# A change to a kernel

A Trainium2 kernel in raw Bass. Each change is traced through the code before it is run; then its result is given, and at the end why.

## The inputs

From the reference program:

~~~python
D_MODEL = 1024
BATCH = 1
SEQ = 1024
DEPTH = 1
DEC_BATCH = 8
DEC_SEQ = 16
PAST_LEN = 512
CHUNK = 64
Q_BLOCK = 128
EPS = 1e-6
D_FF = 2816
MLA_HEADS = 8
Q_LORA = 384
KV_LORA = 256
NOPE_DIM = 64
ROPE_DIM = 32
MLA_V_DIM = 64
ROPE_THETA = 10000.0
FOX_HEADS = 8
FOX_HEAD_DIM = 64
FOX_W = FOX_HEADS * FOX_HEAD_DIM
MIX_W = MLA_HEADS * MLA_V_DIM + FOX_W
IN_COLS = Q_LORA + KV_LORA + ROPE_DIM + 3 * FOX_W + FOX_HEADS
kernel_name = "mla_fox_macaron_streaming_step"
_drawn_inputs = setup_inputs
def setup_inputs(seed: int = 0) -> dict:
    key = jax.random.key(seed)
    ks = jax.random.split(key, 32)
    f32 = jnp.float32
    def nrm(k, shape, scale=1.0):
        return jax.random.normal(k, shape, f32) * scale
    def gain(k, n):
        return 1.0 + 0.02 * jax.random.normal(k, (DEPTH, n), f32)
    return {
        "x_prompt": nrm(ks[0], (BATCH, SEQ, D_MODEL)),
        "x_sample": nrm(ks[1], (DEC_BATCH, DEC_SEQ, D_MODEL)),
        "cache_mla_ckv": nrm(ks[2], (DEPTH, DEC_BATCH, PAST_LEN, KV_LORA)),
        "cache_mla_krope": nrm(ks[3], (DEPTH, DEC_BATCH, PAST_LEN, ROPE_DIM)),
        "cache_fox_k": nrm(ks[4], (DEPTH, DEC_BATCH, PAST_LEN, FOX_HEADS, FOX_HEAD_DIM)),
        "cache_fox_v": nrm(ks[5], (DEPTH, DEC_BATCH, PAST_LEN, FOX_HEADS, FOX_HEAD_DIM)),
        "cache_fox_logf": jax.nn.log_sigmoid(3.0 + nrm(ks[6], (DEPTH, DEC_BATCH, PAST_LEN, FOX_HEADS))),
        "g_ffn1_pre": gain(ks[7], D_MODEL),
        "g_ffn1_post": gain(ks[8], D_MODEL),
        "w_ffn1_gu": nrm(ks[9], (DEPTH, D_MODEL, 2 * D_FF), D_MODEL ** -0.5),
        "w_ffn1_down": nrm(ks[10], (DEPTH, D_FF, D_MODEL), D_FF ** -0.5),
        "g_mix_pre": gain(ks[11], D_MODEL),
        "g_mix_post": gain(ks[12], D_MODEL),
        "w_in": nrm(ks[13], (DEPTH, D_MODEL, IN_COLS), D_MODEL ** -0.5),
        "b_forget": 3.0 + 0.1 * nrm(ks[14], (DEPTH, FOX_HEADS)),
        "g_q_latent": gain(ks[15], Q_LORA),
        "w_q_up": nrm(ks[16], (DEPTH, Q_LORA, MLA_HEADS * (NOPE_DIM + ROPE_DIM)), Q_LORA ** -0.5),
        "g_kv_latent": gain(ks[17], KV_LORA),
        "w_kv_up": nrm(ks[18], (DEPTH, KV_LORA, MLA_HEADS * (NOPE_DIM + MLA_V_DIM)), KV_LORA ** -0.5),
        "w_out": nrm(ks[19], (DEPTH, MIX_W, D_MODEL), MIX_W ** -0.5),
        "g_ffn2_pre": gain(ks[20], D_MODEL),
        "g_ffn2_post": gain(ks[21], D_MODEL),
        "w_ffn2_gu": nrm(ks[22], (DEPTH, D_MODEL, 2 * D_FF), D_MODEL ** -0.5),
        "w_ffn2_down": nrm(ks[23], (DEPTH, D_FF, D_MODEL), D_FF ** -0.5),
    }
def setup_inputs(seed=0):
    import zlib
    import numpy as np
    out = dict(_drawn_inputs(seed))
    spreads = {}
    factors = {'g_ffn1_pre': 3.283,
     'g_ffn1_post': 4.945,
     'g_mix_post': 11.92,
     'g_q_latent': 8.0,
     'g_kv_latent': 3.02,
     'g_ffn2_pre': 21.505,
     'g_ffn2_post': 34.792,
     'cache_fox_logf': 4.089}
    for name, (base, spread) in spreads.items():
        noise = np.random.default_rng([zlib.crc32(name.encode()), seed]).standard_normal(out[name].shape)
        drawn = base * np.exp(spread * noise) if base else spread * noise
        out[name] = __import__('jax').numpy.asarray(drawn.astype(out[name].dtype))
    for name, factor in factors.items():
        out[name] = (out[name] * factor).astype(out[name].dtype)
    return out
~~~

## The kernel

This version passes the check below. Parts that the changes do not touch are left out, as marked.

~~~python
import numpy as np
import concourse.bass as bass
from concourse import mybir
from contextlib import ExitStack
F32, F32R, BF16 = mybir.dt.float32, mybir.dt.float32r, mybir.dt.bfloat16
ACT, ALU, AX = mybir.ActivationFunctionType, mybir.AluOpType, mybir.AxisListType
P = 128
D = 1024
KD = D // P
SEQ, DECB, DECT, PAST = 1024, 8, 16, 512
T = SEQ + DECB * DECT
TT = T // P
PT = SEQ // P
# ... lines 14 to 30 left out
    def sb(self, name, shape, dt=F32):
        return self.ctx.enter_context(self.nc.sbuf_tensor(f"{self.tag}_{name}", shape, dt))
    def ps(self, name, shape, dt=F32):
        return self.ctx.enter_context(self.nc.psum_tensor(f"{self.tag}_{name}", shape, dt))
    def sem(self, name):
        self.sems.append(self.ctx.enter_context(self.nc.semaphore(f"{self.tag}_{name}")))
        return self.sems[-1]
# ... lines 38 to 47 left out
        self.nc, self.tag, self.at, self.end = nc, tag, start, start + size
# ... lines 49 to 54 left out
class Boundary:
    def __init__(self, k, name, acc, acc_ready, ident, post, pre, buffers, flips, turned, groups=(TT,), order=tuple(range(TT))):
        self.acc, self.acc_ready, self.ident, self.turned = acc, acc_ready, ident, turned
        self.post, self.pre, self.flips = post, pre, flips
# ... lines 59 to 61 left out
        self.at = []
# ... lines 63 to 72 left out
        self.by_dve = 0 if pre is not None else 2
        self.summed, self.stored, self.flipped, self.hi_ok, self.lo_ok = [k.sem(f"{name}_{n}") for n in ("summed", "stored", "flipped", "hi_ok", "lo_ok")]
# ... lines 75 to 88 left out
    def load_and_store(self, sp, end=TT, start=0):
# ... lines 90 to 121 left out
    def act(self, act, s):
        self.act_norm(act, s)
        if self.pre is not None and self.tile(s, self.lag + 1) is not None:
# ... lines 125 to 133 left out
    def dve_norm(self, dve, s, low=None):
# ... lines 135 to 143 left out
        for m, t in self.stages(s):
# ... lines 145 to 149 left out
            dst = self.normed_rows[t % 2] if m else self.row(t)
# ... lines 151 to 173 left out
QL, KVL, ROPE, NOPE, VD = 384, 256, 32, 64, 64
H = 8
FW = H * 64
# ... lines 177 to 180 left out
QC, KC = QL // P, KVL // P
# ... lines 182 to 184 left out
        at = 0
# ... lines 186 to 201 left out
        self.both = [(cq, QL, gq_bc[:, :]), (ckv, KVL, gkv_bc[:, :])]
# ... lines 203 to 205 left out
class InputProjection:
# ... lines 207 to 209 left out
    R = 3
# ... lines 211 to 213 left out
        self.xT_hi, self.xT_lo, self.fox_rows, self.cq, self.ckv, self.gate = xT_hi, xT_lo, fox_rows, cq, ckv, gate
        self.w_at = [first_in] + [[k.sem(f"in_w_at{n}{h}") for h in range(2)] for n in range(1, self.NG)]
        self.hi_ok, self.lo_ok, self.piece_used, self.tile_ok, self.taken = [k.sem(f"in_{n}") for n in ("hi_ok", "lo_ok", "piece_used", "tile_ok", "taken")]
# ... lines 217 to 219 left out
    def load_latent(self, sp, m):
# ... lines 221 to 225 left out
        raw, hi, lo, source = self.latent.weights[m]
        sp.dma_start(raw, source).then_inc(self.raw_in, 16)
    def latent_high(self, act, m):
        raw, hi, lo, source = self.latent.weights[m]
        act.wait_ge(self.raw_in, 16 * (len(self.latent.consts) + m + 1))
        act.activation(hi, raw, ACT.Copy).then_inc(self.wide_hi, 1)
    def latent_low(self, dve, m):
        raw, hi, lo, source = self.latent.weights[m]
# ... lines 234 to 236 left out
        t, at = self.order[j], self.latent
        act.wait_ge(self.taken, (self.NG - 1) * TT + j + 1)
        for m, (rows, w, gain) in enumerate(at.both):
# ... lines 240 to 245 left out
        t, at = self.order[j], self.latent
        dve.wait_ge(self.squared, 2 * j + 2)
        for m, (rows, w, gain) in enumerate(at.both):
# ... lines 249 to 254 left out
        for m, (rows, w, gain) in enumerate(at.both):
# ... lines 256 to 368 left out
def feed_forward(nc, tag, ident, acc, acc_at, xT_hi, xT_lo, folded, a_rows, s_rows, t_rows, w_gu, w_down, gu_raw, gu_in, rows_of, entry_pre, exit_post, exit_pre, load_next, follow):
    with Tools(nc, tag) as k:
# ... lines 371 to 393 left out
        bank = k.ps("bank", [P, 8, HALF])
# ... lines 395 to 400 left out
        dn_hi_ok, a_hi_ok, dn_lo_ok, a_lo_ok, eaten, down_ready, taken = [
# ... lines 402 to 421 left out
        if rows_of:
            near = region("near", FFN_AT + KD * 2 * P * 4, KD * 2 * P * 4)
            rows = [near.take("row3", [P, D])[:, :]]
            entry_gain = near.take("entry_gain", [P, D])[:, :]
            last = region("last", slot_at + 7 * 4096 + 6912 + 2304 + 4608, 3 * D * 4)
            rows = [last.take(f"row{n}", [P, D])[:, :] for n in range(3)] + rows
# ... lines 428 to 431 left out
            entry_gain_in, squared, mean_ok, root_ok, rstd_ok, normed, flipped, turned_ok = [
# ... lines 433 to 453 left out
        after = follow(k, lambda j: bank[:, (3, 0, 4)[j % 3], :]) if follow is not None else None
        with k.block() as block:
            @block.sync
            def _(sp):
# ... lines 458 to 460 left out
                def store(at):
                    sp.wait_ge(prod_ok, at.count(4, 4))
                    src = a_st[at.b][:, :].rearrange("p (h n) -> p h n", h=2)
                    dst = a_rows[bass.ds(at.count(P, 0), P), :]
# ... lines 465 to 477 left out
                def down(n):
# ... lines 479 to 488 left out
                    rows = i * P
# ... lines 490 to 723 left out
            def _(dve):
# ... lines 725 to 760 left out
                def product(at, c, half):
                    col = half * TH + c * CW[0]
                    if c == 0 and half == 1 and not (isinstance(at.i, int) and at.count(1, 0) < 2):
                        dve.wait_ge(s_stored, at.like(64, 0))
                    if half:
                        dve.wait_ge(up2_ok, at.count(2, c + 1))
                        dve.wait_ge(silu2_ok, at.count(2, c + 1))
                    else:
                        dve.wait_ge(read[P_24], at.count(2, c + 1))
                        dve.wait_ge(silu1_ok, at.count(2, c + 1))
                    up, gate = (u4, gate2) if half else (u2, gate1)
                    dve.tensor_tensor(a_st[at.b][:, col:col + CW[c]], up[c][:, :], gate[c][:, :], ALU.mult).then_inc(prod_ok, 1)
# ... lines 773 to 949 left out
            def _(pe):
                def product(at, n, c, ready):
                    ready(n, c)
                    for kk in range(KH):
                        last = split_product(pe, place_of(n, c), w_hi[n][:, kk, :], w_lo[n][:, kk, :],
                                             folded.moving(folded.hi[n], c, kk), folded.moving(folded.lo[n], c, kk), kk == 0, kk == KH - 1)
                    last.then_inc(made[n], 1)
                def weights_ready(at):
                    def ready(n, c):
# ... lines 959 to 1062 left out
def latents(nc, tag, ident, cq, ckv, gate, latent, b_forget, cos_sin, q_rows, kv_rows, region, krope, logf, ckv_out, krope_out, logf_out):
    R = 3
    HQ = H * QW // 2
    with Tools(nc, tag) as k:
# ... lines 1067 to 1074 left out
        flip = k.ps("flip", [P, 4, HALF])
        prod = k.ps("prod", [P, 4, HALF])
        consts_in, flipped, hi_ok, lo_ok, made, taken, rotated, roped = [
# ... lines 1078 to 1081 left out
        both = ((cq, QL, cqT_hi, cqT_lo, QC), (ckv, KVL, ckvT_hi, ckvT_lo, KC))
# ... lines 1083 to 1193 left out
KROWS = NM + PT
# ... lines 1195 to 1208 left out
def prompt_attention(nc, tag, ident, ident_bf, mask_bf, spin_cols, kdim, scale, loaded, load_count, stage_head, stage_ops, v_of, o_rows, o_at, load_next, stacked=False):
    with Tools(nc, tag) as k:
# ... lines 1211 to 1232 left out
        staged = k.sem("staged")
# ... lines 1234 to 1240 left out
        s_ready = k.sem("s_ready")
# ... lines 1242 to 1255 left out
        with k.block() as block:
# ... lines 1257 to 1322 left out
            def _(dve):
                def preparation(n, b, step):
                    for r in PREP_AT.get(step, ()):
                        _, hi, lo = prep_parts(b, r)
                        dve.wait_ge(prep_hi, n * PREP + (r + 1))
                        rows = 64 if stacked else kdim
# ... lines 1329 to 1356 left out
                def clear(b):
                    if stacked:
                        return clear_stacked(b)
                    for x in (qT_hi, qT_lo, kT_lo, kT_hi):
                        rows = slice(kdim // 32 * 32, KROWS)
# ... lines 1362 to 1469 left out
def mla_prompt(nc, ident, ident_bf, mask_bf, spin_cols, q_rows, kv_rows, krope, o_rows, load_next):
    def stage(pool, n, q_st, k_st, done):
        pool.tensor_copy(q_st[:, :, :], q_rows[:, 0:PT, bass.ds(n * QW, QW)]).then_inc(done, 1)
        pool.tensor_copy(k_st[:, :, 0:NOPE], kv_rows[:, :, bass.ds(n * (NOPE + VD), NOPE)]).then_inc(done, 1)
# ... lines 1474 to 1477 left out
def load_fox_rows(sp, fox_rows, rows, loaded):
    for n in range(3):
        sp.dma_start(rows[n][:, :, :], fox_rows[n, 0:SEQ, :].rearrange("(t p) n -> p t n", p=P)).then_inc(loaded, 16)
def fox_prompt(nc, ident, ident_bf, mask_bf, spin_cols, tri, ones, logf, rows, loaded, o_rows, load_next):
    scale = 64 ** -0.5
    with Tools(nc, "decay") as k:
        q_decay = k.sb("q_decay", [P, PT, H, 2])
        k_decay = k.sb("k_decay", [P, PT, H, 2])
        with Tools(nc, "cumsum") as c:
            within = c.ps("within", [P, PT, H])
            totals = c.ps("totals", [P, PT, H])
            cum = c.sb("cum", [P, PT, H])
            cum_hi = c.sb("cum_hi", [P, PT, H], F32R)
            cum_lo = c.sb("cum_lo", [P, PT, H])
            before = c.sb("before", [P, PT, H])
            summed, step = c.sem("summed"), c.sem("step")
            with k.block() as block:
# ... lines 1495 to 1500 left out
                def _(dve):
# ... lines 1502 to 1507 left out
                    dve.tensor_tensor(cum[:, :, :], within[:, :, :], before[:, :, :], ALU.add).then_inc(step, 1)
                    dve.wait_ge(step, PT + 1)
                    dve.tensor_copy(cum_hi[:, :, :], cum[:, :, :]).then_inc(step, 1)
                    dve.wait_ge(step, PT + 2)
                    dve.tensor_tensor(cum_lo[:, :, :], cum[:, :, :], plain(cum_hi[:, :, :]), ALU.subtract).then_inc(step, 1)
# ... lines 1513 to 1516 left out
        def stage(pool, n, q_st, k_st, done):
            pool.tensor_copy(q_st[:, :, 0:64], rows[0][:, :, bass.ds(n * 64, 64)]).then_inc(done, 1)
            pool.tensor_copy(q_st[:, :, 72:74].unsqueeze(2), q_decay[:, :, bass.ds(n, 1), :]).then_inc(done, 1)
            pool.memset(q_st[:, :, 74:76], 1 / scale).then_inc(done, 1)
            pool.tensor_copy(k_st[:, :, 0:64], rows[1][:, :, bass.ds(n * 64, 64)]).then_inc(done, 1)
            pool.memset(k_st[:, :, 72:74], 1.0).then_inc(done, 1)
            pool.tensor_copy(k_st[:, :, 74:76].unsqueeze(2), k_decay[:, :, bass.ds(n, 1), :]).then_inc(done, 1)
# ... lines 1524 to 1526 left out
NEW = DECT
CK = PAST // P
KEYS = PAST + NEW
PAIR = 2 * NEW
BH = DECB * H
assert BH == 64 and H * NEW == P and PAST % 64 == 0 and NEW <= 64
def load_setup_rows(sp, cache_logf, fox_rows, ckv_out, krope_out, w_kv_up, logf_out, s, rows_in):
    tail = slice(SEQ, T)
    for dst, src in ((s["logs_in"][:, :, :, :], cache_logf.rearrange("b (p r) h -> p b r h", r=CK)), (s["fq"][:, :], fox_rows[0, tail, :]),
# ... lines 1536 to 1538 left out
        sp.dma_start(dst, src).then_inc(rows_in, 16)
def load_keys(sp, at, kr, fk, cache_krope, cache_fk, loaded):
    for dst, src in ((kr, cache_krope), (fk, cache_fk)):
        sp.dma_start(dst[:, :, :], cache_rows(src, at)).then_inc(loaded, 16)
def cache_rows(src, at):
    return src[at, :, :].rearrange("b (p r) n -> p (b r) n", r=CK)
def sample_setup(nc, ident, q_sample, select, rows_in, load_first_keys, s):
    with Tools(nc, "setup") as k:
        logs_r = k.sb("logs_r", [P, CK, DECB, H])
        logs = k.sb("logs", [BH, KEYS])
        ones = k.sb("ones", [BH, KEYS])
        cum = k.sb("cum", [BH, KEYS])
        logs_in, new_logs, fq, fk, cn, kn = [s[n] for n in ("logs_in", "new_logs", "fq", "fk", "cn", "kn")]
# ... lines 1552 to 1558 stand in the diff
            def _(sp):
# ... lines 1560 to 1566 stand in the diff
                pool.memset(ones[:, :], 1.0).then_inc(ready, 1)
            @block.tensor
            def _(pe):
                pe.wait_ge(rows_in, 112)
                pe.wait_ge(regrouped, 1)
                for r in range(CK):
                    last = pe.transpose(flip[0:BH, 0, r * P:r * P + P], logs_r[:, r, :, :].rearrange("p b h -> p (b h)"), ident[:, :])
                last.then_inc(flipped, 1)
                for n, rows in ((1, fq), (2, fk)):
                    for c in range(4):
                        last = pe.transpose(flip[:, n, c * P:c * P + P], rows[:, c * P:c * P + P], ident[:, :])
                    last.then_inc(flipped, 1)
# ... lines 1579 to 1581 left out
                pe.transpose(flip[0:BH, 3, KVL + P:KVL + P + NEW], new_logs[:, :, :].rearrange("t b h -> t (b h)"), ident[0:NEW, 0:NEW]).then_inc(flipped, 1)
                heads = q_sample[:, :].rearrange("p (h n) -> p h n", n=QW)
                for n in range(4, 8):
                    pe.wait_ge(moved, n - 3)
# ... lines 1586 to 1591 left out
                    last.then_inc(flipped, 1)
                for n in range(8, 12):
                    pe.wait_ge(moved, n - 3)
# ... lines 1595 to 1597 left out
                    last.then_inc(flipped, 1)
                for n in range(12, 16):
                    pe.wait_ge(moved, 12 if n == 12 else n - 3)
# ... lines 1601 to 1604 left out
                    last.then_inc(flipped, 1)
            @block.vector
            def _(dve):
                dve.wait_ge(rows_in, 112)
                dve.tensor_copy(logs_r[:, :, :, :].rearrange("p r b h -> p b r h"), logs_in[:, :, :, :]).then_inc(regrouped, 1)
                dve.wait_ge(flipped, 1)
                dve.tensor_copy(logs[:, 0:PAST].rearrange("q (p r) -> q r p", r=CK), flip[0:BH, 0, :].rearrange("q (r p) -> q r p", r=CK)).then_inc(moved, 1)
                dve.wait_ge(flipped, 2)
                dve.wait_ge(ready, 1)
                for j in range(2):
                    for c in range(4):
                        src = flip[64 * j:64 * j + 64, 1, c * P:c * P + P].rearrange("p (b t) -> p b t", t=NEW)
                        last = dve.tensor_scalar(s["qbd"][64 * j:64 * j + 64, c, :, j * NEW:(j + 1) * NEW], src, 64 ** -0.5, None, ALU.mult)
                last.then_inc(moved, 1)
                dve.wait_ge(flipped, 3)
                dve.tensor_copy(s["knT"][:, :, :], flip[:, 2, :].rearrange("p (c n) -> p c n", c=4)).then_inc(moved, 1)
                dve.wait_ge(flipped, 4)
                dve.tensor_copy(s["cnT"][:, :, :], flip[:, 3, 0:KVL].rearrange("p (c n) -> p c n", c=KC))
                dve.tensor_copy(s["krnT"][:, :], flip[0:ROPE, 3, KVL:KVL + P])
                dve.tensor_copy(logs[:, PAST:KEYS], flip[0:BH, 3, KVL + P:KVL + P + NEW]).then_inc(moved, 1)
                for n in range(4, 8):
                    dve.wait_ge(flipped, n + 1)
                    hs = slice(n % 2 * 4, n % 2 * 4 + 4)
# ... lines 1628 to 1634 stand in the diff
                for n in range(12, 16):
                    dve.wait_ge(flipped, n + 1)
                    c, hs = (n - 12) // 2, slice(n % 2 * 4, n % 2 * 4 + 4)
                    dve.tensor_copy(s["qcT"][:, c, :, hs, :].rearrange("p b h t -> p h b t"), flip[:, n % 4, :].rearrange("p (h b t) -> p h b t", h=4, t=NEW)).then_inc(moved, 1)
                dve.wait_ge(ready, 2)
# ... lines 1640 to 1646 stand in the diff
                dve.wait_ge(sel_at, 32)
                grid = sel_high.rearrange("q b (h t) -> q (b h) t", t=NEW)
                dve.tensor_tensor(grid, grid, s["l_new"][BH:P, :].unsqueeze(1).broadcast_to([BH, BH, NEW]), ALU.mult)
def sample_attention(nc, ident, ident_bf, mask_bf, pair_pick, s, cache_ckv, cache_krope, cache_fk, cache_fv, fox_rows, ckv_out, o_rows, prompt_rows, prompt_loaded, keys_in):
    with Tools(nc, "dec") as k:
        ckv_in, kr, fk = [[s[f"{n}{b}"] for b in range(2)] for n in ("ckv_in", "kr", "fk")]
        ckv = [k.sb(f"ckv{b}", [P, CK, KVL]) for b in range(2)]
        fv = [s["fv0"], s["fv1"]]
# ... lines 1655 to 1664 stand in the diff
        p_sb = [k.sb(f"p_sb{m}", [P, KEYS]) for m in range(2)]
        pT = [k.sb(f"pT{m}", [P, CK, P]) for m in range(2)]
        pTn = [k.sb(f"pTn{m}", [NEW, P]) for m in range(2)]
        nmax, total, inverse = [k.sb(n, [P, 2, 2]) for n in ("nmax", "total", "inverse")]
        head_scale = k.sb("head_scale", [P, 2, 2])
        folded = k.sb("folded", [P, 64])
        o_mla = k.sb("o_mla", [P, DECB, KVL])
        o_fox = k.sb("o_fox", [P, DECB, 64])
        flip = k.ps("flip", [P, 2, HALF])
        scores = k.ps("scores", [P, 3 * HALF])
        mla_at, fox_at = 0, 3 * HALF - KEYS
        pT_ps = k.ps("pT_ps", [P, 2, HALF])
        o_ps = k.ps("o_ps", [P, HALF])
        out_bank = [pT_ps[:, 0, :], o_ps[:, :]]
        span = [scores[:, mla_at:mla_at + KEYS], scores[:, fox_at:fox_at + KEYS]]
        cached_part = [span[0][:, 0:PAST], span[1][:, NEW:KEYS]]
        new_part = [span[0][:, PAST:KEYS], span[1][:, 0:NEW]]
        p_cached = [p_sb[0][:, 0:PAST], p_sb[1][:, NEW:KEYS]]
        p_new = [p_sb[0][:, PAST:KEYS], p_sb[1][:, 0:NEW]]
        pTn_ps = [scores[0:NEW, HALF + (m + 1) * P:HALF + (m + 2) * P] for m in range(2)]
        values_in = [k.sem(f"values_in{b}") for b in range(2)]
# ... lines 1686 to 1704 stand in the diff
                def values(i, b):
                    sp.wait_ge(pv_ok, i * 4 + (2 * b + 2))
                    sp.dma_start(fv[b][:, :, :], cache_rows(cache_fv, bass.ds(i * 2 + b, 1))).then_inc(values_in[b], 16)
                    new = bass.ds(i * (2 * NEW) + (b * NEW + SEQ), NEW)
                    sp.dma_start(cn[b][:, :], ckv_out[new, :]).then_inc(values_in[b], 16)
                    sp.dma_start(vn[b][:, :], fox_rows[2, new, :]).then_inc(values_in[b], 16)
                with sp.Fori(0, DECB // 2 - 1) as i:
                    for b in range(2):
                        values(i, b)
                        sp.wait_ge(flip_ready, i * (2 * FLIPS) + (2 * FLIPS + (b + 1) * FLIPS))
                        load_keys(sp, bass.ds(i * 2 + (b + 2), 1), kr[b], fk[b], cache_krope, cache_fk, keys_in[b])
                        sp.wait_ge(kept, i * 2 + (b + 3))
                        sp.dma_start(ckv_in[b][:, :, :], cache_rows(cache_ckv, bass.ds(i * 2 + (b + 2), 1))).then_inc(keys_in[b], 16)
                for b in range(2):
# ... lines 1719 to 1739 stand in the diff
                    return act.activation(dst, src, ACT.Copy)
                def keep(i2, b):
                    act.wait_ge(keys_in[b], i2 * (16 * LOADS) + 16 * LOADS)
                    act.wait_ge(pv_ok, i2 * 4 + (2 * b + 2))
                    copy(ckv[b][:, :, :], ckv_in[b][:, :, :]).then_inc(kept, 1)
                def exponents(i2, b):
                    act.wait_ge(max_ok, i2 * 4 + (2 * b + 2))
                    for m in range(2):
                        act.activation(p_sb[m][:, :], span[m], ACT.Exp, bias=nmax[:, b, m:m + 1],
                                       scale=QW ** -0.5 if m == 0 else 1.0, accum_out=total[:, b, m:m + 1]).then_inc(exp_ok, 1)
                def stream(i, b, follows):
# ... lines 1751 to 1766 stand in the diff
                    for b in range(2):
                        stream(i, b, True)
                for b in range(2):
                    stream(DECB // 2 - 1, b, b == 0)
            @block.vector
            def _(dve):
                def maxima(i2, b):
                    for m in range(2):
                        dve.wait_ge(s_ready, i2 * 4 + (4 + 2 * b + m + 1))
                        dve.tensor_reduce(nmax[:, b, m:m + 1], span[m], axis=AX.X, op=ALU.max, negate=True).then_inc(max_ok if m else raw_max, 1)
                        if m == 0:
                            dve.wait_ge(raw_max, i2 * 2 + (b + 1))
                            dve.tensor_scalar(nmax[:, b, 0:1], nmax[:, b, 0:1], QW ** -0.5, None, ALU.mult).then_inc(max_ok, 1)
                def outputs(i, b):
                    n, n2 = i * 2 + b, i * 4 + 2 * b
                    dve.wait_ge(exp_ok, n2 + 2)
                    dve.reciprocal(inverse[:, b, :], total[:, b, :]).then_inc(inverse_ok, 1)
                    dve.wait_ge(inverse_ok, n + 1)
                    dve.wait_ge(pv_ok, n2 + (4 + 1))
                    dve.tensor_scalar(o_mla[:, bass.ds(n, 1), :], out_bank[0][:, 0:KVL].unsqueeze(1), inverse[:, b, 0:1], None, ALU.mult).then_inc(mla_taken, 1)
                    dve.tensor_scalar(head_scale[:, b, :], pair_pick, inverse[:, b, 1:2], None, ALU.mult).then_inc(scaled_ok, 1)
                    dve.wait_ge(scaled_ok, n + 1)
                    dve.wait_ge(pv_ok, n2 + (4 + 2))
                    dve.tensor_scalar(folded[:, :], o_ps[:, 0:64], head_scale[:, b, 0:1], None, ALU.mult).then_inc(half_ok, 1)
# ... lines 1791 to 1801 stand in the diff
                        stream(i, b, True)
                for b in range(2):
                    stream(DECB // 2 - 1, b, b == 0)
            @block.tensor
            def _(pe):
                pe.sem_inc(flip_ready, 2 * FLIPS)
                pe.sem_inc(kept, 2)
                pe.sem_inc(s_ready, 4)
# ... lines 1810 to 1823 stand in the diff
                        last = pe.matmul(out, w, x, start=(c == 0), stop=(c == len(pairs) - 1 and not more))
                    return last
# ... lines 1826 to 1849 stand in the diff
                    pe.wait_ge(mla_taken, n + 1)
                    for m in range(2):
                        pe.wait_ge(exp_ok, n2 + (m + 1))
                        for r in range(CK):
                            last = pe.transpose(pT_ps[:, m, r * P:r * P + P], p_cached[m][:, r * P:r * P + P], ident[:, :])
                        if m == 0:
                            last.then_inc(pt_ready, 1)
                    for m in range(2):
# ... lines 1858 to 1868 stand in the diff
                    pe.wait_ge(fox_taken, n + 1)
                    for r in range(CK):
                        for c in range(4):
                            rows = slice(c * PAIR, c * PAIR + PAIR)
                            pe.matmul(o_ps[rows, 0:P], pT[1][:, r, rows], fv[b][:, r, c * P:c * P + P], start=(r == 0), stop=False)
                    for c in range(4):
                        rows = slice(c * PAIR, c * PAIR + PAIR)
                        last = pe.matmul(o_ps[rows, 0:P], pTn[1][:, rows], vn[b][:, c * P:c * P + P], start=False, stop=True)
# ... lines 1877 to 1884 left out
        with Tools(nc, "back") as e:
# ... lines 1886 to 1891 left out
            with e.block() as block:
# ... lines 1893 to 1915 left out
                def _(dve):
                    for n, (b, m) in enumerate(units):
                        dve.wait_ge(hop, n + 1)
                        if m == 0:
                            dve.tensor_copy(olT[:, :, :, b, :], banks[n % 4][:, 0:KVL].rearrange("p (c h t) -> p c h t", c=KC, t=NEW)).then_inc(hopped, 1)
# ... lines 1921 to 1928 left out
def output_projection(nc, tag, ident, w_out, raw, raw_at, w_at, ring_at, folded, acc, post, pre, load_next):
    with Tools(nc, tag) as k:
# ... lines 1931 to 1937 left out
        flip = k.ps("flip", [P, 2, HALF])
        leave_flip = k.ps("leave_flip", [P, 4, HALF])
        w_lo = [k.sem(f"w_lo_{n}") for n in ("pool", "dve")]
        w_hi, flipped, hi_ok, lo_ok, made, taken = [k.sem(n) for n in ("w_hi", "flipped", "hi_ok", "lo_ok", "made", "taken")]
# ... lines 1942 to 2035 left out
def layer(nc, x_prompt, x_sample, cache_ckv, cache_krope, cache_fk, cache_fv, cache_logf, g1_pre, g1_post, w1_gu, w1_down,
# ... lines 2037 to 2040 left out
    a_rows = [nc.dram_tensor(f"a_rows{n}", [FF, T], F32, kind="Internal").ap() for n in range(2)]
# ... lines 2042 to 2046 left out
    with Tools(nc, "all") as k:
        ident = k.sb("ident", [P, P])
# ... lines 2049 to 2090 left out
        with Tools(nc, "mix") as m:
            fox_loaded = m.sem("fox_loaded")
            logf, krope = m.sb("logf", [P, TT, H]), m.sb("krope", [P, TT, ROPE])
            with Tools(nc, "lat") as l:
# ... lines 2095 to 2100 left out
                ckv, gate = top.take("ckv", [P, TT, KVL + ROPE]), top.take("gate", [P, TT, H])
# ... lines 2102 to 2107 left out
                kv_rows, q_rows = up.take("kv_rows", [P, PT, D]), up.take("q_rows", [P, TT, H * QW])
                latents(nc, "latents", ident, cq, ckv, gate, latent, b_forget, cos_sin, q_rows, kv_rows, up,
                        krope, logf, ckv_out, krope_out, logf_out)
            own = {}
            places = (
                (Region(nc, "dec_tail", xT_at + KD * T * 8 - KC * D * 4, KC * D * 4), dict(w_kv=[P, KC, D])),
                (Region(nc, "dec_past", xT_at + (PT * D + TT * H * QW) * 4, KD * T * 8 - (PT * D + TT * H * QW + KC * D) * 4),
                 dict(logs_in=[P, DECB, CK, H], new_logs=[NEW, DECB, H], cn=[P, KVL], kn=[P, ROPE], fq=[P, FW])),
                (Region(nc, "dec_high", nc.sbuf_usable_end // 32 * 32 - 2 * CK * (KVL + ROPE + FW) * 4 - FW * 4, 2 * CK * (KVL + ROPE + FW) * 4 + FW * 4),
# ... lines 2117 to 2123 stand in the diff
            keys_in = [m.sem(f"keys_in{b}") for b in range(2)]
            def load_first_keys(sp):
                for b in range(2):
                    load_keys(sp, bass.ds(b, 1), own[f"kr{b}"], own[f"fk{b}"], cache_krope, cache_fk, keys_in[b])
                    sp.dma_start(own[f"ckv_in{b}"][:, :, :], cache_rows(cache_ckv, bass.ds(b, 1))).then_inc(keys_in[b], 16)
            mla_prompt(nc, ident, ident_bf, mask_bf[:, 0:P], mask_bf[:, 0:2 * P], q_rows, kv_rows, krope, acc,
                       lambda sp: load_setup_rows(sp, cache_logf, fox_rows, ckv_out, krope_out, w_kv_up, logf_out, own, setup_in))
            with Tools(nc, "dec_all") as d:
# ... lines 2132 to 2145 left out
def kernel(**inputs):
# ... lines 2147 to 2179 left out
    y, ckv, krope, fox, logf = (r[f"out_{n}"] for n in outs)
    results = [y[:SEQ].reshape(1, SEQ, D), y[SEQ:].reshape(DECB, DECT, D)]
    for rows, lead in ((slice(0, SEQ), (1, 1, SEQ)), (slice(SEQ, T), (1, DECB, DECT))):
# ... lines 2183 to 2185 left out
~~~

## The check

Each version is built for the chip and then run in the instruction-level simulator with its race detector on. The run must end, and the outputs must be finite and agree with the reference within bounds. A version can fail by a data race, a semaphore race, a deadlock, NaN or inf, wrong values, a read of memory that it has not written, or a refusal by the build. The simulator fills memory that was never written with NaN and refuses most reads of bytes that still belong to an earlier tile.

## Change 1, to the kernel above

~~~diff
--- before.py
+++ after.py
@@ -1552,7 +1552,7 @@
         qnT = k.sb("qnT", [NOPE, H, P])
         wkT = k.sb("wkT", [NOPE, H, KVL])
         flip = k.ps("flip", [P, 4, HALF])
-        regrouped, sel_at, flipped, moved, ready, scanned = [k.sem(n) for n in ("regrouped", "sel_at", "flipped", "moved", "ready", "scanned")]
+        spread, regrouped, sel_at, flipped, moved, ready, scanned = [k.sem(n) for n in ("spread", "regrouped", "sel_at", "flipped", "moved", "ready", "scanned")]
         sel_low, sel_high = s["aug_l"][0:BH, :, :], s["aug_l"][BH:P, :, :]
         with k.block() as block:
             @block.sync
@@ -1560,7 +1560,11 @@
                 sp.dma_start(sel_low, select).then_inc(sel_at, 16)
                 sp.dma_start(sel_high, select).then_inc(sel_at, 16)
                 load_first_keys(sp)
+                sp.wait_ge(moved, 8)
+                for r in range(1, CK):
+                    sp.dma_start(s["qrT"][r * ROPE:r * ROPE + ROPE, :, :, :], s["qrT"][0:ROPE, :, :, :]).then_inc(spread, 16)
                 sp.wait_ge(sel_at, 32)
+                sp.wait_ge(spread, 16 * (CK - 1))
             @block.gpsimd
             def _(pool):
                 pool.memset(s["qbd"][:, :, :, :], 0.0).then_inc(ready, 1)
@@ -1628,7 +1632,7 @@
                     if n < 6:
                         dve.tensor_copy(qnT[:, hs, :], flip[0:NOPE, n % 4, :].rearrange("p (h n) -> p h n", h=4)).then_inc(moved, 1)
                     else:
-                        dve.tensor_copy(s["qrT"][:, :, hs, :].rearrange("p b h t -> p h b t"), flip[0:ROPE, n % 4, :].rearrange("p (h b t) -> p h b t", h=4, t=NEW)).then_inc(moved, 1)
+                        dve.tensor_copy(s["qrT"][0:ROPE, :, hs, :].rearrange("p b h t -> p h b t"), flip[0:ROPE, n % 4, :].rearrange("p (h b t) -> p h b t", h=4, t=NEW)).then_inc(moved, 1)
                 for n in range(8, 12):
                     dve.wait_ge(flipped, n + 1)
                     dve.tensor_copy(wkT[:, (n - 8) * 2:(n - 8) * 2 + 2, :], flip[0:NOPE, n % 4, :].rearrange("p (h n) -> p h n", h=2)).then_inc(moved, 1)
@@ -1640,7 +1644,8 @@
                 dve.wait_ge(moved, 16)
                 dve.tensor_tensor_scan(cum[:, :], ones[:, :], logs[:, :], 0.0, ALU.mult, ALU.add).then_inc(scanned, 1)
                 dve.wait_ge(scanned, 1)
-                dve.tensor_scalar(s["aug_r"][0:BH, :], cum[:, :], -1.0, None, ALU.mult)
+                dve.tensor_scalar(s["aug_r"][0:BH, 0:PAST].rearrange("q (r p) -> q r p", r=CK), cum[:, 0:PAST].rearrange("q (p r) -> q r p", r=CK), -1.0, None, ALU.mult)
+                dve.tensor_scalar(s["aug_r"][0:BH, PAST:KEYS], cum[:, PAST:KEYS], -1.0, None, ALU.mult)
                 dve.memset(s["aug_r"][BH:P, :], 1.0)
                 dve.tensor_copy(s["l_new"][BH:P, :], cum[:, PAST:KEYS]).then_inc(scanned, 1)
                 dve.wait_ge(scanned, 2)
@@ -1655,10 +1660,10 @@
         cn = [k.sb(f"cn{b}", [NEW, KVL]) for b in range(2)]
         vn = [k.sb(f"vn{b}", [NEW, FW]) for b in range(2)]
         ckvT = k.sb("ckvT", [P, KC, PAST])
-        krT = k.sb("krT", [ROPE, PAST])
+        krT = k.sb("krT", [P, P])
         fkT = k.sb("fkT", [P, 4, PAST])
         qc = [k.sb(f"qc{b}", [P, KC, P]) for b in range(2)]
-        qr = [k.sb(f"qr{b}", [ROPE, P]) for b in range(2)]
+        qr = k.sb("qr", [P, 2, CK, P])
         qf = [k.sb(f"qf{b}", [P, 4, 2 * NEW]) for b in range(2)]
         qa = [k.sb(f"qa{b}", [P, P]) for b in range(2)]
         kf_new = [k.sb(f"kf_new{b}", [P, 4, NEW]) for b in range(2)]
@@ -1686,19 +1691,17 @@
         staged = k.sem("staged")
         kept = k.sem("kept")
         flip_ready = k.sem("flip_ready")
-        flip_ok = [k.sem("flip_ok_act"), k.sem("flip_ok_dve")]
+        by_act, by_dve = k.sem("flips_by_act"), k.sem("flips_by_dve")
+        zeroed, new_ok = k.sem("zeroed"), k.sem("new_ok")
         s_ready = k.sem("s_ready")
         raw_max, max_ok, exp_ok, pt_ready, pt_ok = [k.sem(n) for n in ("raw_max", "max_ok", "exp_ok", "pt_ready", "pt_ok")]
         pv_ok = k.sem("pv_ok")
         inverse_ok, scaled_ok, half_ok, mla_taken, fox_taken = [k.sem(n) for n in ("inverse_ok", "scaled_ok", "half_ok", "mla_taken", "fox_taken")]
-        LOADS, STAGES, FLIPS = 3, 5, 7
-        flips = [([P, c, "ckv"], ckvT[:, c, :]) for c in range(KC)] + [([ROPE, 0, "kr"], krT[:, :])] + [([P, c, "fk"], fkT[:, c, :]) for c in range(4)]
-        def flip_rows(b, g, r):
-            (_, c, what), _ = flips[g]
-            source = {"ckv": ckv_in, "kr": kr, "fk": fk}[what][b]
-            return source[:, r, :] if what == "kr" else source[:, r, c * P:c * P + P]
-        def flip_number(b, g):
-            return b * FLIPS + g
+        LOADS, STAGES, FLIPS = 3, 4 + CK, 7
+        bank = [flip[:, 0, :], flip[:, 1, :], pT_ps[:, 1, :]]
+        flips = [("ckv", c, ckvT[:, c, :]) for c in range(KC)] + [("kr", 0, krT[:, :])] + [("fk", c, fkT[:, c, :]) for c in range(4)]
+        flip_at = [0, 1, 2, 0, 1, 2, 0]
+        act_flips, dve_flips = (1, 4, 6), (0, 2, 3, 5)
         with k.block() as block:
             @block.sync
             def _(sp):
@@ -1719,21 +1722,23 @@
                     values(DECB // 2 - 1, b)
             @block.gpsimd
             def _(pool):
+                pool.memset(qr[:, :, :, :], 0.0).then_inc(zeroed, 1)
+                pool.wait_ge(zeroed, 1)
                 with pool.Fori(0, DECB // 2) as i:
                     for b in range(2):
                         n = i * 2 + b
                         pool.wait_ge(s_ready, i * 4 + (2 * b + 2))
                         pool.tensor_copy(qc[b][:, :, :].unsqueeze(2), s["qcT"][:, :, bass.ds(n, 1), :, :].rearrange("p c b h t -> p c b (h t)")).then_inc(staged, 1)
-                        pool.tensor_copy(qr[b][:, :].unsqueeze(1), s["qrT"][:, bass.ds(n, 1), :, :].rearrange("p b h t -> p b (h t)")).then_inc(staged, 1)
+                        for r in range(CK):
+                            rows = slice(r * ROPE, r * ROPE + ROPE)
+                            pool.tensor_copy(qr[rows, b, r, :].unsqueeze(1), s["qrT"][rows, bass.ds(n, 1), :, :].rearrange("p b h t -> p b (h t)")).then_inc(staged, 1)
                         pool.tensor_copy(qf[b][:, :, :].unsqueeze(2), s["qbd"][:, :, bass.ds(n, 1), :]).then_inc(staged, 1)
                         pool.tensor_copy(qa[b][:, :].unsqueeze(1), s["aug_l"][:, bass.ds(n, 1), :]).then_inc(staged, 1)
                         pool.tensor_copy(kf_new[b][:, :, :], s["knT"][:, :, bass.ds(n * NEW, NEW)]).then_inc(staged, 1)
-            def take_flips(eng, copy, parity, i2, b):
-                for g, ((parts, _, _), dst) in enumerate(flips):
-                    G = flip_number(b, g)
-                    if G % 2 == parity:
-                        eng.wait_ge(flip_ready, i2 * (2 * FLIPS) + (2 * FLIPS + G + 1))
-                        copy(dst, flip[0:parts, parity, :]).then_inc(flip_ok[parity], 1)
+            def take_flip(eng, copy, g, i2, b, taken):
+                what, _, dst = flips[g]
+                eng.wait_ge(flip_ready, i2 * (2 * FLIPS) + ((2 + b) * FLIPS + g + 1))
+                copy(dst, bank[flip_at[g]][:, 0:P] if what == "kr" else bank[flip_at[g]]).then_inc(taken, 1)
             @block.scalar
             def _(act):
                 def copy(dst, src):
@@ -1751,16 +1756,16 @@
                     def cached(m):
                         return copy(pT[m][:, :, :], pT_ps[:, m, :].rearrange("p (r n) -> p r n", r=CK))
                     act.wait_ge(pt_ready, i * 4 + (2 * b + 1))
-                    cached(0)
+                    cached(0).then_inc(pt_ok, 1)
                     act.wait_ge(pt_ready, i * 4 + (2 * b + 2))
-                    copy(pTn[0][:, :], pTn_ps[0])
-                    copy(pTn[1][:, :], pTn_ps[1]).then_inc(pt_ok, 1)
                     cached(1).then_inc(pt_ok, 1)
                     if follows:
-                        take_flips(act, copy, 0, i + b, 1 - b)
+                        for g in act_flips:
+                            take_flip(act, copy, g, i + b, 1 - b, by_act)
                         keep(i + b, 1 - b)
                         exponents(i + b, 1 - b)
-                take_flips(act, copy, 0, 0, 0)
+                for g in act_flips:
+                    take_flip(act, copy, g, 0, 0, by_act)
                 keep(0, 0)
                 exponents(0, 0)
                 with act.Fori(0, DECB // 2 - 1) as i:
@@ -1791,11 +1796,16 @@
                     dve.wait_ge(half_ok, n + 1)
                     dve.scalar_tensor_tensor(o_fox[:, bass.ds(n, 1), :], o_ps[:, 64:P].unsqueeze(1), head_scale[:, b, 1:2], folded[:, :].unsqueeze(1), ALU.mult, ALU.add).then_inc(fox_taken, 1)
                 def stream(i, b, follows):
+                    dve.wait_ge(pt_ready, i * 4 + (2 * b + 2))
+                    for m in range(2):
+                        dve.tensor_copy(pTn[m][:, :], pTn_ps[m]).then_inc(new_ok, 1)
                     if follows:
-                        take_flips(dve, dve.tensor_copy, 1, i + b, 1 - b)
+                        for g in dve_flips:
+                            take_flip(dve, dve.tensor_copy, g, i + b, 1 - b, by_dve)
                         maxima(i + b, 1 - b)
                     outputs(i, b)
-                take_flips(dve, dve.tensor_copy, 1, 0, 0)
+                for g in dve_flips:
+                    take_flip(dve, dve.tensor_copy, g, 0, 0, by_dve)
                 maxima(0, 0)
                 with dve.Fori(0, DECB // 2 - 1) as i:
                     for b in range(2):
@@ -1810,14 +1820,26 @@
                 pe.sem_inc(pv_ok, 4)
                 for free in (mla_taken, fox_taken):
                     pe.sem_inc(free, 1)
-                def transpose_keys(i2, b):
+                def taken(i2, b, act_count, dve_count):
+                    pe.wait_ge(by_act, i2 * (2 * len(act_flips)) + (b * len(act_flips) + act_count))
+                    pe.wait_ge(by_dve, i2 * (2 * len(dve_flips)) + (b * len(dve_flips) + dve_count))
+                def transpose_keys(i2, b, last_stream=None):
                     pe.wait_ge(keys_in[b], i2 * (16 * LOADS) + 16 * LOADS)
-                    for g, ((parts, _, _), _) in enumerate(flips):
-                        G = flip_number(b, g)
-                        if not isinstance(i2, int) or G // 2 or i2:
-                            pe.wait_ge(flip_ok[G % 2], i2 * FLIPS + G // 2)
-                        for r in range(CK):
-                            last = pe.transpose(flip[0:parts, G % 2, r * P:r * P + P], flip_rows(b, g, r), ident[:, :])
+                    act_at, dve_at = i2 * (2 * len(act_flips)) + b * len(act_flips), i2 * (2 * len(dve_flips)) + b * len(dve_flips)
+                    for g, (what, c, _) in enumerate(flips):
+                        to = bank[flip_at[g]]
+                        if g == 2 and last_stream is not None:
+                            pe.wait_ge(pt_ok, last_stream + 2)
+                        if g == 4:
+                            pe.wait_ge(by_act, act_at + 1)
+                        if g in (3, 5, 6):
+                            pe.wait_ge(by_dve, dve_at + {3: 1, 5: 2, 6: 3}[g])
+                        if what == "kr":
+                            last = pe.transpose(to[:, 0:P], kr[b][:, :, :].rearrange("p r n -> p (r n)"), ident[:, :])
+                        else:
+                            rows = {"ckv": ckv_in, "fk": fk}[what][b]
+                            for r in range(CK):
+                                last = pe.transpose(to[:, r * P:r * P + P], rows[:, r, c * P:c * P + P], ident[:, :])
                         last.then_inc(flip_ready, 1)
                 def product(out, pairs, more):
                     for c, (w, x) in enumerate(pairs):
@@ -1826,24 +1848,23 @@
                 def score(i2, b, last_stream=None):
                     n = i2 * 2 + b
                     new = bass.ds(n * NEW, NEW)
-                    def copied(groups):
-                        for e in range(2):
-                            pe.wait_ge(flip_ok[e], i2 * FLIPS + (flip_number(b, groups) + 1 - e) // 2)
                     def head_pairs(out, keys):
                         for c in range(4):
                             pe.matmul(out[c * PAIR:c * PAIR + PAIR, :], qf[b][:, c, :], keys(c), start=True, stop=False)
                     pe.wait_ge(staged, n * STAGES + STAGES)
-                    copied(KC + 1)
-                    product(cached_part[0], [(qc[b][:, c, :], ckvT[:, c, :]) for c in range(KC)] + [(qr[b][:, :], krT[:, :])], False)
+                    taken(i2, b, 1, 2)
+                    product(cached_part[0], [(qc[b][:, c, :], ckvT[:, c, :]) for c in range(KC)], True)
+                    for r in range(CK):
+                        pe.matmul(cached_part[0][:, r * P:r * P + P], qr[:, b, r, :], krT[:, :], start=False, stop=(r == CK - 1))
                     if last_stream is not None:
-                        pe.wait_ge(pt_ok, last_stream + 1)
+                        pe.wait_ge(new_ok, last_stream + 2)
                     head_pairs(new_part[1], lambda c: kf_new[b][:, c, :])
                     pe.matmul(new_part[1], qa[b][:, :], s["aug_r"][:, PAST:KEYS], start=False, stop=False)
                     pe.matmul(new_part[1], ident_bf[:, :], mask_bf, start=False, stop=True)
-                    product(new_part[0], [(qc[b][:, c, :], s["cnT"][:, c, new]) for c in range(KC)] + [(qr[b][:, :], s["krnT"][:, new])], False).then_inc(s_ready, 1)
-                    copied(FLIPS)
+                    product(new_part[0], [(qc[b][:, c, :], s["cnT"][:, c, new]) for c in range(KC)] + [(qr[0:ROPE, b, 0, :], s["krnT"][:, new])], False).then_inc(s_ready, 1)
+                    taken(i2, b, len(act_flips), len(dve_flips))
                     head_pairs(cached_part[1], lambda c: fkT[:, c, :])
-                    pe.matmul(cached_part[1], qa[b][:, :], s["aug_r"][:, 0:PAST].rearrange("q (p r) -> q r p", r=CK), start=False, stop=True).then_inc(s_ready, 1)
+                    pe.matmul(cached_part[1], qa[b][:, :], s["aug_r"][:, 0:PAST], start=False, stop=True).then_inc(s_ready, 1)
                 def stream(i, b, follows):
                     n2 = i * 4 + 2 * b
                     n = i * 2 + b
@@ -1858,11 +1879,12 @@
                         last = pe.transpose(pTn_ps[m], p_new[m], ident[:, :])
                     last.then_inc(pt_ready, 1)
                     if follows:
-                        transpose_keys(i + b, 1 - b)
+                        transpose_keys(i + b, 1 - b, n2)
                         score(i + b, 1 - b, n2)
                     pe.wait_ge(values_in[b], i * (16 * LOADS) + 16 * LOADS)
                     pe.wait_ge(kept, i * 2 + (b + 3))
                     pe.wait_ge(pt_ok, n2 + 2)
+                    pe.wait_ge(new_ok, n2 + 2)
                     for r in range(CK):
                         pe.matmul(out_bank[0][:, 0:KVL], pT[0][:, r, :], ckv[b][:, r, :], start=(r == 0), stop=False)
                     pe.matmul(out_bank[0][:, 0:KVL], pTn[0][:, :], cn[b][:, :], start=False, stop=True).then_inc(pv_ok, 1)
@@ -2117,7 +2139,7 @@
                  dict(fk=[P, FW], **{f"{n}{b}": [P, CK, w] for b in range(2) for n, w in (("ckv_in", KVL), ("kr", ROPE), ("fk", FW))})),
                 (Region(nc, "dec_x", xT_at, (PT * D + TT * H * QW) * 4), dict(
                     qbd=[P, 4, DECB, 2 * NEW], qcT=[P, KC, DECB, H, NEW], aug_l=[P, DECB, P], knT=[P, 4, P], cnT=[P, KC, P], krnT=[ROPE, P],
-                    qrT=[ROPE, DECB, H, NEW], aug_r=[P, KEYS], l_new=[P, NEW], fv0=[P, CK, FW], fv1=[P, CK, FW])))
+                    qrT=[P, DECB, H, NEW], aug_r=[P, KEYS], l_new=[P, NEW], fv0=[P, CK, FW], fv1=[P, CK, FW])))
             for region, parts in places:
                 own |= {name: region.take(name, shape) for name, shape in parts.items()}
             setup_in = m.sem("setup_in")
~~~

### Trace

1. Hunks in order.
- Setup: new semaphore `spread`; SP waits `moved` 8, then three DMAs copy `qrT[0:32]` to partitions 32, 64, 96. The DVE writes `qrT[0:ROPE]`; `aug_r` is written permuted in two ops.
- `krT` becomes [128,128], `qr` becomes [128,2,4,128]; `by_act`, `by_dve`, `zeroed`, `new_ok`; `STAGES` = 8; third flip bank `pT_ps[:, 1, :]`.
- Pool: memset of `qr`, four `qr` copies per stream.
- ACT: `pt_ok` now on `cached(0)` and `cached(1)`; flips 1, 4, 6. The `pTn` copies move to DVE, with flips 0, 2, 3, 5.
- PE: new `transpose_keys`, `taken`, four rope matmuls, a `new_ok` wait.
- Region `dec_x`: `qrT` takes 128 partitions.

2. Setup. DVE `moved` counts: `logs` 1, `qbd` 2, `knT` 3, new logs 4, n=4..7 give 5..8. The `qrT` writes are n=6, 7, so `sp.wait_ge(moved, 8)` covers both. Three DMAs of 16 give 48 = `16 * (CK - 1)`, waited on in full with no intermediate value. Bytes per partition of `qrT` stay 8·8·16·4 = 4096. `aug_r[:, r*128+p]` receives `-cum[p*4+r]`, the order the matmul previously formed by rearranging; both ops follow `dve.wait_ge(scanned, 1)` and write disjoint columns.

3. Rope values. `kr` is [p, r, n] with key p·4+r; the transpose of `p (r n)` gives `krT[r*32+n, p]`. `qr[:, b, r, :]` is nonzero only on partitions 32r..32r+31, so the product is the sum over n of q[n,m]·kr[p,r,n], landing at column r·128+p, the column order of `ckvT`. The other partitions are zeroed by the memset, ordered by `pool.wait_ge(zeroed, 1)`. Accumulation: `product(..., True)` starts at c=0 over the 512 columns of scores bank 0; the four `start=False` matmuls add onto set bits. Staging is 1+4+1+1+1 = 8 = `STAGES`. Overwriting `qr[.., b]` for stream n waits `s_ready` 2n+2; with the preload of 4, that is both scores of stream n−2. The reads of `qr` are covered.

4. Flip banks inside one stream. g0→flip0 (DVE), g1→flip1 (ACT), g2→pT_ps1 (DVE), g3→flip0 (DVE), g4→flip1 (ACT), g5→pT_ps1 (DVE), g6→flip0 (ACT). g3 waits `by_dve`+1 (g0), g4 `by_act`+1 (g1), g5 `by_dve`+2 (g2), g6 `by_dve`+3 (g3). Each names the previous reader of its bank. Across streams, g0 and g1 follow `taken(i2, b, 3, 4)` of the previous score on PE. `take_flip` waits 14·i2+(2+b)·7+g+1: stream 0, g0 needs 15 = 14+1; stream 7 (i2=3, b=1), g6 needs 42+21+7 = 70 = 14+56. `taken(i2, b, 1, 2)` means g1 and g0, g2: both `ckvT` halves and `krT`.

5. `pT_ps[:, 1, :]` as a flip bank. In stream n, g2 waits `pt_ok` 2n+2, which is `cached(1)` of stream n. The next probability transposes into it come after `taken(.., 3, 4)`, which includes g5. `out_bank[0]` is `pT_ps[:, 0, :]`, a separate bank. No overlap remains here.

6. Overwrites of `ckvT`, `krT`, `fkT`. Copies for stream n+1 wait `flip_ready` raised by transposes issued after score n. The Trainium skill, "PSUM — Partial Sum Buffer", states that matmuls start and complete in program order, so the score's reads are finished by then.

7. Scores banks. `mla_at` 0: bank 0 holds cached MLA, columns 512..527 new MLA. `fox_at` = 1536−528 = 1008: new fox 1008..1023 in bank 1, cached fox in bank 2. `pTn_ps` sits at 640..895, also bank 1. DVE reads `pTn_ps` after `pt_ready` 2n+2, which follows `exp_ok` 2n+2, so ACT has left bank 1. PE writes bank 1 again only after `new_ok` 2n+2. `maxima` and `exponents` of n+1 follow through `s_ready` and `max_ok`. Bank 1 has one engine at a time.

8. Rewriting `pTn` on DVE. It waits `pt_ready` 2n+2, raised by transposes issued after the PV matmuls of stream n−1, the last readers. The reader waits `pe.wait_ge(new_ok, n2 + 2)`. `pT` is covered by `pt_ok`: stream 0 gives 1, 2; stream 7 gives 15, 16.

9. Is `flip_ready` still safe for SP? `sp.wait_ge(flip_ready, 14i+14+7(b+1))` at i=0, b=0 is 21, the end of stream 0's seven flips; still seven increments per stream. `keys_in` waits are unchanged.

10. Waits that left with `flip_ok`. The guard `if not isinstance(i2, int) or G // 2 or i2` skipped waits for value 0. In the new first call, i2=0, b=0, the values are 1, 1, 2, 3 and `taken` 1/2, 3/4; none is zero. `by_act` has ACT alone as producer, `by_dve` and `new_ok` DVE alone, `pt_ok` ACT alone. `spread` has three DMAs but one wait on the total.

11. Cycle test, stream n. PE: probability transposes, `pt_ready` 2n+2. ACT copies `cached(0)`, `cached(1)`; DVE copies `pTn`. PE g0, g1, then g2 after `pt_ok`; DVE takes g0; g3; ACT takes g1; g4; DVE g2; g5; DVE g3; g6. Score waits `staged`, from Pool, which needs only older `s_ready`. DVE `maxima` waits `s_ready`, which needs `new_ok` (already raised) and `by_dve`+4 (before `maxima` in DVE order). PV needs `kept` n+3, which with preload 2 is `keep` of stream n, done one stream earlier. `keep(n+1)` waits `pv_ok` 2(n+1)+2, the PV of n−1 with preload 4. `outputs` n follows PV n; PE stream n+1 waits `mla_taken` n+2, raised there. The chain has no loop, and the last stream skips flips on all three engines alike.

12. Was any ACT ordering lost? Before, `pTn` copies on ACT preceded `exponents(n+1)`; now `new_ok`→PE score→`s_ready`→`max_ok` supplies that order. The `pTn_ps` transposes of stream n+1 wait `exp_ok` of n+1, which lies after `maxima(n+1)`, itself after the DVE `pTn` copies of n through the same chain.

13. Legality. Pool copies start at partitions 0, 32, 64, 96 with 32 partitions, SBUF to SBUF, source and destination aligned; register offsets lie in the free dimension only. The rope matmul is [128,128]×[128,128] fp32 inside one bank. `qr[0:ROPE, b, 0, :]` and `krnT` both start at partition 0. The `kr` transpose input is [128,128] contiguous, fp32. DMAs on SP do not cast. Registers: more loop-dependent expressions on PE and Pool; the Trainium skill does not say the limit.

14. Space. `qr` grows from 1024 to 4096 bytes per partition, `krT` shrinks from 2048 to 512: net +1536 bytes. PSUM stays 2+3+2+1 = 8 banks. The SBUF total cannot be formed from the printed lines; `Region.take` is left out.

15. Weighing. No fault was found in counts, banks or values. The riskiest new access is the reuse of `pT_ps[:, 1, :]` for flips g2 and g5, closed by `pe.wait_ge(pt_ok, last_stream + 2)` and by `taken(i2, b, len(act_flips), len(dve_flips))`. Residual risk lies in a build refusal over space or registers. The forecast is a pass.

Verdict before the run: it passes the check (chance of passing: 77 in 100).

### Result

The version failed with a data race.

~~~text
RaceCondition: Serialization hazard (Pool instruction with Q7 core 2 reading SBUF partitions 32-47 then Pool instruction with Q7 core 0 reading SBUF partitions 32-47): the earlier instruction is Pool instruction #296 and engine Pool is only synchronized with Pool instructions through #295 when the current instruction issues; two Q7 cores both reading, or both writing, the same 16 SBUF partitions at the same time can corrupt data and hang the Pool engine (seen on trn2 hardware). Make the Pool engine wait for the earlier instruction's completion before it issues the current one.
Earlier instruction:
I-9713 :  PL TensorCopy out=[dt.float32@dec_qc0_set:[[256, 128], [1, 256]]] in=[dt.float32@dec_x_qcT_7724_set:R[Pool_tmp_9720][[2048, 128], [1024, 2], [1, 128]]]  update:S[dec_staged]++1
Current instruction:
I-9725 :  PL TensorCopy out=[dt.float32@dec_qr_set+32896:[[1024, 32], [1, 128]]] in=[dt.float32@dec_x_qrT_7729_set:R[Pool_tmp_9730][[1024, 32], [1, 128]]]  update:S[dec_staged]++1
~~~

## Trying a fix

The message names two Pool reads. #296 is the `qc` copy: 128 partitions from 0, so core 2 reads 32-47. The current copy has output offset 32896 = 32*1024 + 128, thus b=0, r=1 of the new `qr` loop. Its operands start at partition 32, so core 0 serves 32-47. Pool is synchronized only through #295, and the r=0 copy between them waits for nothing. The new loop with `rows = slice(r * ROPE, r * ROPE + ROPE)` set this off. The reverse slip follows it: `qf` again covers 128 partitions while cores 0 and 1 may still be in r=1, 2 or 3. A repair needs a completion wait on each side of the loop. Pool alone raises `staged`, 8 per stream: `n * STAGES + 1` counts `qc`, `n * STAGES + 1 + CK` the rope copies. Within the loop each core keeps its own order on disjoint partitions.

~~~diff
--- before.py
+++ after.py
@@ -1730,7 +1730,9 @@
                         pool.wait_ge(s_ready, i * 4 + (2 * b + 2))
                         pool.tensor_copy(qc[b][:, :, :].unsqueeze(2), s["qcT"][:, :, bass.ds(n, 1), :, :].rearrange("p c b h t -> p c b (h t)")).then_inc(staged, 1)
+                        pool.wait_ge(staged, n * STAGES + 1)
                         for r in range(CK):
                             rows = slice(r * ROPE, r * ROPE + ROPE)
                             pool.tensor_copy(qr[rows, b, r, :].unsqueeze(1), s["qrT"][rows, bass.ds(n, 1), :, :].rearrange("p b h t -> p b (h t)")).then_inc(staged, 1)
+                        pool.wait_ge(staged, n * STAGES + (1 + CK))
                         pool.tensor_copy(qf[b][:, :, :].unsqueeze(2), s["qbd"][:, :, bass.ds(n, 1), :]).then_inc(staged, 1)
                         pool.tensor_copy(qa[b][:, :].unsqueeze(1), s["aug_l"][:, bass.ds(n, 1), :]).then_inc(staged, 1)
~~~

Both changes of start partition now wait for every earlier Pool copy. Each wait counts only increments already issued, so neither can deadlock: stream 0 needs 1 and 5, stream 7 needs 57 and 61, and eight increments per stream remain. The next stream's `qc` starts at partition 0 like the copies before it. No space is added. The main risk is a later fault in the flips or scores that this early stop hid; extra Pool register expressions are a smaller one. Chance of passing: 85 in 100.

The patched version passed the check.

The pass confirms the two waits together; neither was tested alone, and the patched version was not run on a chip. The patch cures the fault and keeps the whole change, giving up overlap of Pool's cores at each wait. The forecast's "Both changes of start partition" is wrong: the start goes 0, 32, 64, 96 and back to 0, and the first wait stands before r=0, which starts at partition 0 like `qc`.

## Why change 1 failed

The deciding rule comes from the message: two Q7 cores must not both read, or both write, the same 16 partitions at once, even in different tensors. Cores count from the operand's start partition. The Trainium skill, "GPSIMD Engine Reference", adds that consecutive Pool instructions are no barrier between cores. Before the change the `qr[b]` copy also started at partition 0, so the cores matched. The message reports corruption and hangs seen on trn2; the chip was not run.

The trace in hindsight. Step 13 passed the new copies on alignment and placement: "Pool copies start at partitions 0, 32, 64, 96 with 32 partitions, SBUF to SBUF, source and destination aligned". It never looked at their neighbours on that engine. Step 3 counted `staged` (1+4+1+1+1 = 8) only against `STAGES`, the count on which PE waits.

Three of the four copies start off partition 0, which no staging copy of the original loop did, and full-width copies stand on both sides. The skill's warning that the eight cores run unsynchronised called for a question there.

Step 15 therefore named the wrong riskiest access and expected any residual trouble from space or registers. The counts in steps 3, 4, 9, 11 and 14 recount correctly, and the patched version passed with all of them unchanged.

To carry over. When a change adds or moves Pool compute instructions so that operands near each other in the Pool stream start at different partitions, work out which Q7 core reads or writes each 16 partitions in each instruction. Where two cores both read, or both write, the same 16 partitions, look for a Pool wait on the earlier instruction's completion somewhere between the two, even for read against read of different tensors and even when other Pool instructions stand between them.
